# A change to a kernel

A Trainium2 kernel in raw Bass. Each change is traced through the code before it is run; then its result is given, and at the end why.

## The inputs

From the reference program:

~~~python
D_MODEL = 1024
BATCH = 1
SEQ = 128
DEPTH = 2
DEC_BATCH = 1
DEC_SEQ = 1024
PAST_LEN = 128
GRID_W = 64
HEAD_DIM = 64
D_POOL = D_MODEL // 4
D_ATTN = D_MODEL // 2
D_DELTA = D_MODEL // 4
D_MIX = D_POOL + D_ATTN + D_DELTA
POOL_WINDOWS = (2, 4, 8, 16)
N_POOL_GROUPS = 4
POOL_GROUP_DIM = D_POOL // N_POOL_GROUPS
N_Q_HEADS = D_ATTN // HEAD_DIM
N_KV_HEADS = 2
Q_PER_KV = N_Q_HEADS // N_KV_HEADS
D_KV = N_KV_HEADS * HEAD_DIM
N_DELTA_HEADS = D_DELTA // HEAD_DIM
CONV_K = 4
CHUNK = 64
Q_BLOCK = 128
ROPE_THETA = 10000.0
EPS = 1e-6
IN_WIDTHS = (D_POOL, D_POOL, D_ATTN, D_KV, D_KV, D_ATTN, 3 * D_DELTA, 2 * N_DELTA_HEADS, 2 * N_DELTA_HEADS, D_DELTA)
D_IN = sum(IN_WIDTHS)
kernel_name = "hybrid_pool_gqa_deltanet_diffusion_step"
~~~

The reference program's inputs, by name, type and shape:

~~~text
x_prompt: float32 [1, 128, 1024]
x_sample: float32 [1, 1024, 1024]
cache_attn_k: float32 [1, 2, 128, 2, 64]
cache_attn_v: float32 [1, 2, 128, 2, 64]
state_delta: float32 [1, 2, 2, 4, 64, 64]
c: float32 [1, 1024]
c_ctx: float32 [1024]
w_mod: float32 [2, 1024, 3072]
b_mod: float32 [2, 3072]
norm_pre: float32 [2, 1024]
norm_post: float32 [2, 1024]
w_in: float32 [2, 1024, 2832]
w_out: float32 [2, 1024, 1024]
pool_w: float32 [2, 4, 64, 64]
pool_scale: float32 [2, 256]
q_norm: float32 [2, 64]
k_norm: float32 [2, 64]
conv_w: float32 [2, 4, 768]
a_log: float32 [2, 2, 4]
dt_bias: float32 [2, 2, 4]
o_norm: float32 [2, 64]
~~~

## The kernel

This version passes the check below. Parts that the changes do not touch are left out, as marked.

~~~python
from contextlib import ExitStack
import math
import concourse.bass as bass
from concourse import mybir
F32 = mybir.dt.float32
F32R = mybir.dt.float32r
ALU = mybir.AluOpType
ACT = mybir.ActivationFunctionType
AX_X = mybir.AxisListType.X
AX_XY = mybir.AxisListType.XY
P = 128
DEPTH = 2
D = 1024
KD = D // P
N_LAT, N_CTX = 1024, 128
T = N_LAT + N_CTX
NT = T // P
CTX = NT - 1
GRP = 384
HD = 64
NQ, NKV, NDH = 8, 2, 4
# ... lines 22 to 28 left out
CHUNKS = [(O_DELTA, WC, "delta"), (O_DELTA + WC, WC, "delta"), (O_DELTA + 2 * WC, WC, "delta"),
# ... lines 30 to 38 left out
N_MASK = 6
LEVELS = 6
CHUNK = 64
HALF = CHUNK // 2
# ... lines 43 to 71 left out
        last = nc.tensor.matmul(out, a_lo(i), b_hi(i), start=False, stop=(i == n - 1))
    return last
def load_x(nc, io, eng, l, t, dst, done):
    src = io["x_prompt"][0] if t == CTX else io["x_sample"][0, t * P:t * P + P, :]
    if l:
        src = layer(io["y"], l - 1)[t * P:t * P + P, :]
    eng.dma_start(dst, src).then_inc(done, 16)
LOADS = ["x0", "x1", "x2", "x3", "w0", "w1", "x4", "x5", "x6", "i0", "w2", "x7", "x8", "w3", "i1"]
HEAD = ["x0", "x1", "x2", "x3", "w0", "x4", "w1", "c0", "x5", "x6", "c1", "w2", "x7", "x8", "c2", "w3", "c3"]
X_RING = 4
# ... lines 82 to 86 left out
def enter_memory(nc, m, l):
    with ExitStack() as ctx:
        def sb(name, shape, dt=F32):
            return ctx.enter_context(nc.sbuf_tensor(f"in_{name}_{l}", shape, dt))
        def both(name, shape):
            with nc.sbuf_tensor(f"in_{name}_{l}", shape, F32) as raw:
                pass
            return raw, sb(f"{name}_lo", shape, F32R)
# ... lines 95 to 128 left out
def enter(nc, io, m, l, ctx, v, before=None):
    sem = Sems(nc, ctx, f"in{l}")
# ... lines 131 to 160 left out
        sem(n) for n in ("cleared", "csil_done", "mod_mm", "mod_copied", "mod_turned"))
    summed, root, scaled, x_turned, x_copied = (sem(n) for n in ("summed", "root", "scaled", "x_turned", "x_copied"))
# ... lines 163 to 173 left out
    ps, h_hi, z, zc, zu = m["ps"], v["h_hi"], m["z"], m["zc"], m["zu"]
# ... lines 175 to 194 left out
    def h_parts(g):
        cut = min(GRP * g + GRP, N_LAT)
# ... lines 197 to 202 left out
    def units(kind, cols, first=False):
# ... lines 204 to 209 left out
        return sum(len(units(kind, cols)) for _, cols, kind in CHUNKS[:i])
# ... lines 211 to 215 left out
    def loads_of(i):
        c0, cols, _ = CHUNKS[i]
# ... lines 218 to 223 left out
    def x_square(act, t):
        if l == 0:
            act.wait_ge(x_in[t % X_RING], 16 * (t // X_RING + 1))
            act.drain()
            src, junk = x[:, t % X_RING, :], sq
        else:
# ... lines 230 to 232 left out
            src, junk = before["y"][t % 2], xn[:]
        nc.scalar.activation(junk, src, ACT.Square, accum_out=ss[:, t:t + 1]).then_inc(summed, 1)
# ... lines 235 to 239 left out
    def x_scale(dve, t):
# ... lines 241 to 243 left out
        src = x[:, t % X_RING, :] if l == 0 else before["y"][t % 2]
        nc.vector.tensor_scalar(xn_tile(t), src, rsq[:, t:t + 1], None, ALU.mult).then_inc(scaled, 1)
    def x_scaled(eng, t):
        eng.wait_ge(scaled, t + 1)
    def x_turn(pe, t):
        pe.wait_ge(scaled, t + 1)
# ... lines 250 to 254 left out
    def x_copy(act, t):
        act.wait_ge(x_turned, t + 1)
        tk = slice(P * t, P * t + P)
        nc.scalar.activation(h_raw(slice(0, KD), tk), x_banks(t), ACT.Copy).then_inc(x_copied, 1)
# ... lines 259 to 262 left out
            last = nc.vector.tensor_scalar(h_raw(k, tk), h_raw(k, tk), m["scale"][:, l, k, c:c + 1],
                                           m["shift"][:, l, k, c:c + 1], ALU.mult, ALU.add)
# ... lines 265 to 267 left out
    def vector_loads(sp):
        sp.dma_start(m["rows"][:], layer(io["rows"], l).partition_broadcast(P)).then_inc(rows_in, 16)
# ... lines 270 to 273 left out
    def first_split(dve):
# ... lines 275 to 278 left out
        nc.vector.tensor_tensor(lo[:], raw[:], hi[:].bitcast(F32), ALU.subtract).then_inc(lo_done, 1)
    def sync(sp):
        def weights(i):
# ... lines 282 to 285 left out
            for at, c0, cols in loads_of(i):
                sp.dma_start(wst[:, i % 2, :, at:at + cols], w_dram[:, :, c0:c0 + cols]).then_inc(w_in[i % 2], 16)
# ... lines 288 to 294 left out
        def gates(i):
            nonlocal stored
            c0, cols, kind = CHUNKS[i]
# ... lines 298 to 302 left out
        if l == 0:
            sp.dma_start(cond, io["cond"]).then_inc(cond_in, 16)
            sp.dma_start(m["cols"][:], io["cols"].rearrange("l p c -> p l c")).then_inc(vec_in, 16)
            for name in LOADS:
                i = int(name[1])
                if name[0] == "x":
                    if i >= X_RING:
                        sp.wait_ge(scaled, i - X_RING + 1)
# ... lines 311 to 317 left out
            sp.wait_ge(scaled, NT)
# ... lines 319 to 343 left out
        for c in range(2):
            sp.dma_start(io["gc_rows"][c].rearrange("t x i -> (t x) i"),
                         gc_rows[:, CHUNK * c:CHUNK * c + CHUNK]).then_inc(rows_out, 16)
# ... lines 347 to 432 left out
    def vector(dve, last_half=None):
        def split(i):
# ... lines 435 to 441 left out
            nc.vector.tensor_tensor(lo, raw, hi.bitcast(F32), ALU.subtract).then_inc(lo_done, 1)
# ... lines 443 to 521 left out
        def low_part(g, k):
            tk = slice(GRP * g, GRP * g + GRP)
            dve.wait_ge(h_high, KD * g + k + 1)
            nc.vector.tensor_tensor(h_low(k, tk), h_raw(k, tk), h_hi[:, k, tk].bitcast(F32),
                                    ALU.subtract).then_inc(h_done, 1)
        def next_columns(n):
# ... lines 528 to 530 left out
            src = ps[:, 7, 0:2 * KD].rearrange("p (j c) -> p j c", c=2)
            dst = m["shift"][:, i] if part == 0 else mod[:]
            nc.vector.tensor_tensor(dst, src, bias, ALU.add).then_inc(columns_read, 1)
# ... lines 534 to 538 left out
                nc.vector.scalar_tensor_tensor(out=m["scale"][:, i], in0=mod[:], scalar=1.0, in1=w, op0=ALU.add, op1=ALU.mult)
# ... lines 540 to 557 left out
            nc.vector.scalar_tensor_tensor(out=m["scale"][:, 0], in0=mod[:], scalar=1.0,
                                           in1=m["npre"][0].unsqueeze(2).broadcast_to([P, KD, 2]), op0=ALU.add, op1=ALU.mult)
# ... lines 560 to 621 left out
    def tensor(pe):
# ... lines 623 to 710 left out
        for i, (c0, cols, kind) in enumerate(CHUNKS):
# ... lines 712 to 718 left out
            for a, g in units(kind, cols, i == 0):
                if n >= NB:
                    pe.wait_ge(emptied, n - NB + 1)
                if kind == "tokens":
                    rows = slice(P * a, P * a + P)
# ... lines 724 to 726 left out
                else:
                    mc = min(P, cols)
                    ch, tk = slice(P * a, P * a + mc), slice(GRP * g, GRP * g + GRP)
# ... lines 730 to 736 left out
    def scalar(act):
        def extra(n):
# ... lines 739 to 749 left out
            elif n == decay0 + 1:
# ... lines 751 to 756 left out
                for c in range(2):
                    for half in range(2):
                        src = ps[64 * half:64 * half + 64, 7, 72 + 72 * c:144 + 72 * c]
                        last = nc.scalar.activation(
                            m["egl"][64 * half:64 * half + 64, c].rearrange("p t d h -> p (t d h)"),
                            src.rearrange("p (x two) -> p x two", two=2)[:, :, half], ACT.Exp)
                last.then_inc(decay_act, 1)
            elif n == decay0 + 2:
                act.wait_ge(rows_mm, 1)
                nc.scalar.activation(gc_rows[:], ps[0:NT * 8, 6, 0:P], ACT.Copy).then_inc(rows_done, 1)
            elif turn0 <= n < turn0 + NT:
                t = n - turn0
                act.wait_ge(turned, t + 1)
                nc.scalar.activation(conv_tile(t, slice(0, 4)), ps[:, 6, :].rearrange("p (b c) -> p b c", c=P), ACT.Copy)
                nc.scalar.activation(conv_tile(t, slice(4, 6)), ps[:, 7, 0:256].rearrange("p (b c) -> p b c", c=P),
                                     ACT.Copy).then_inc(tok_copied, 1)
        def high_part(g, k):
            tk = slice(GRP * g, GRP * g + GRP)
            act.wait_ge(modulated, KD * g + k + 1)
            nc.scalar.activation(h_hi[:, k, tk], h_raw(k, tk), ACT.Copy).then_inc(h_high, 1)
        if l == 0:
            act.dma_start(m["rows"][:], layer(io["rows"], l).partition_broadcast(P)).then_inc(rows_in, 16)
# ... lines 779 to 794 left out
        else:
# ... lines 796 to 809 left out
            nc.scalar.activation(hi[:, :, 0:WC], raw[:, :, 0:WC], ACT.Copy).then_inc(w1_high, 1)
# ... lines 811 to 814 left out
        for i, (c0, cols, kind) in enumerate(CHUNKS):
            for a, g in units(kind, cols, i == 0):
                act.wait_ge(product, n + 1)
                src = ps[:, ring(n), :]
                if kind == "tokens":
                    last = nc.scalar.activation(z[:, a, c0 - O_Q:c0 - O_Q + WC], src[:, 0:WC], ACT.Copy)
                    if cols > WC:
                        last = nc.scalar.activation(m["ba"][:, a, :], src[:, WC:cols], ACT.Copy)
                    last.then_inc(emptied, 1)
                elif kind == "gate":
                    if gates >= 3:
                        act.wait_ge(g_out[gates % 3], 16 * (gates // 3))
                    nc.scalar.activation(gate[:, gates % 3, :], src[:, 0:GRP], ACT.Silu).then_inc(emptied, 1)
                    gates += 1
                else:
# ... lines 830 to 833 left out
                    last = nc.scalar.activation(dst[:, b, col:col + lat], src[:, 0:lat], ACT.Copy)
                    if lat < GRP:
                        last = nc.scalar.activation(dst[:, b, 2 * pad + N_LAT:2 * pad + T], src[:, lat:GRP], ACT.Copy)
# ... lines 837 to 843 left out
TURN = [("x1", 0), ("uw0", -1), ("gb", 1), ("y1", 0), ("uw1", -1), ("x2", 0), ("kq", 1), ("ex", 1), ("y2", 0),
        ("gpq0", -1), ("x3", 0), ("gram", 1), ("y3", 0), ("gpq1", -1), ("x4", 0), ("y4", 0), ("t00", 1),
        ("x5", 0), ("t01", 1), ("y5", 0), ("au", -1)]
# ... lines 847 to 854 left out
POOL_BANKS = (0, 1, 2, 3, 6, 7)
# ... lines 856 to 868 left out
def mix_and_project(nc, io, m, l, more):
    with ExitStack() as ctx:
        sem = Sems(nc, ctx, f"delta{l}")
        def sb(name, shape):
            return place_in.enter_context(nc.sbuf_tensor(f"delta_{name}_{l}", shape, F32))
        def both(name, shape):
            return [sb(f"{name}{d}", shape) for d in range(2)]
# ... lines 876 to 879 left out
        S = both("S", [P, S_CTX + 1, 2, HD])
        place_in = turn_memory
        KQ = sb("KQ", [P, 2, 4, P])
        GB = sb("GB", [P, 3, 2, 4 * CHUNK])
        D = both("D", [P, 2, 2, CHUNK])
        EK = sb("EK", [P, 2, 3 * 8 * CHUNK + 2 * 4 * HD])
# ... lines 886 to 893 stand in the diff
        turn_memory.close()
        scan_memory.close()
        ps, local, of = m["ps"], m["local"], m["of"]
        zc, zu = m["zc"], m["zu"]
        kgn = [m["zz"][:, 6 * CW + 8 * HD * d:6 * CW + 8 * HD * (d + 1)].rearrange("p (j h e) -> p j h e", j=2, h=4) for d in range(2)]
        def token_blocks(t, blocks):
            return zc[:, blocks, cv_col(t):cv_col(t) + P]
        def gqp(d, t):
            x = token_blocks(t, slice(0, 6)) if d == 0 else gq1[:, t]
            return x.rearrange("p (c x) (n e) -> p c x n e", c=2, n=2)
# ... lines 904 to 911 stand in the diff
            [sem(f"{n}{d}") for d in range(2)] for n in
            ("x_mm", "x_out", "y_mm", "y_out", "uw_mm", "uw_out", "gqp_mm", "gq_out", "p_out", "s_mm", "s_done"))
        s_in, state_out_done = sem("s_in"), sem("state_out")
        pool_mm, pool_out = sem("pool_mm"), sem("pool_out")
        attn = attention(nc, io, m, l, ctx, attn_memory, au_out, o_out, state_out_done)
        attn_memory.close()
        of_memory.close()
        out = project_out(nc, io, m, l, ctx, attn, more)
        nxt = enter(nc, io, m, l + 1, ctx, more, out) if more else None
# ... lines 921 to 926 stand in the diff
            m, s = CHUNK // 2 ** i, 2 ** i
            return (local[:, L_LEVEL + LEVELS * d + i, :].rearrange("p (m s) -> p m s", s=s).unsqueeze(1)
                    .broadcast_to([P, 2, m, s]))
        def later(x, i, d):
            return x.rearrange("p (m two s) -> p m two s", two=2, s=2 ** i)[:, :, 1 - d]
        def earlier(x, i, d):
            return x.rearrange("p (m two s) -> p m two s", two=2, s=2 ** i)[:, :, d]
# ... lines 934 to 937 left out
        def by_block(x, i):
            return x.rearrange("p (m s) -> p m s", s=2 ** i)
        def flat(x):
            return x.rearrange("p h i -> p (h i)")
        def heads(bank, off=0):
            return ps[:, bank, off:off + 4 * CHUNK].rearrange("p (h e) -> p h e", e=CHUNK)
# ... lines 944 to 949 left out
        def beside(a, b):
            return bass.AP(tensor=a.tensor, offset=a.offset, ap=[list(a.ap[0]), [b.offset - a.offset, 2], [1, CHUNK]])
        with nc.Block() as block:
            @block.sync
            def _(sp):
                def row_terms(j):
                    if j >= 3:
                        sp.wait_ge(gb_add, 2 * (j - 2))
                    for c in range(2):
                        sp.dma_start(GB[rows(c), j % 3], io["gc_rows"][c, turn_tile(j)].rearrange("x i -> (x i)")
                                     .partition_broadcast(CHUNK)).then_inc(gb_in[j % 3], 16)
# ... lines 961 to 977 left out
            @block.gpsimd
            def _(pool):
                for d in range(2):
                    last = nc.gpsimd.memset(S[d][:, 0], 0.0)
# ... lines 982 to 989 stand in the diff
                    if j >= 2:
                        pool.wait_ge(gqp_mm[d], j - 1)
                    def by(x):
                        return (x[:, t, 4 * d:4 * d + 4].rearrange("p (b h) -> p b h", h=2).unsqueeze(3)
                                .broadcast_to([P, 2, 2, HD]))
                    def split(x):
                        return x[d][:, jj].rearrange("p (b h) e -> p b h e", h=2)
                    q, k = (token_blocks(t, slice(2 * i, 2 * i + 2)).rearrange("p b (h e) -> p b h e", e=HD) for i in range(2))
                    nc.gpsimd.tensor_tensor(split(kgn), k, by(m["neg"]), ALU.mult)
                    nc.gpsimd.tensor_tensor(split(kdb), k, by(m["ekd"]), ALU.mult)
                    nc.gpsimd.tensor_tensor(split(qg), q, by(m["eg"]), ALU.mult).then_inc(scaled, 1)
                def diagonal(j, d):
                    if j >= 2:
                        pool.wait_ge(p_out[d], j - 1)
                    nc.gpsimd.tensor_tensor(
                        diag[d][:, j % 2], local[:, L_ID, :].unsqueeze(1).unsqueeze(1).broadcast_to([P, 2, 2, CHUNK]),
                        m["egl"][:, :, turn_tile(j), d, :].unsqueeze(3).broadcast_to([P, 2, 2, CHUNK]),
                        ALU.mult).then_inc(diag_done, 1)
                def mask_level(j, i):
                    for d in range(2):
                        if j >= 1:
                            pool.wait_ge(x_mm[d], 5 * (j - 1) + i)
                        nc.gpsimd.tensor_tensor(by_pair(later(flat(ML[d][:, i - 1]), i, d)),
                                                later_pairs(EA[d][:, j % 3, :, 0].rearrange("p a n i -> p a (n i)"), i, d),
                                                level_mask(i, d), ALU.mult).then_inc(ml_done, 1)
                def first_level(j):
                    for d in range(2):
# ... lines 1017 to 1019 left out
                        nc.gpsimd.tensor_tensor(pairs(TR[d][:, j % 2, 1]), EA[d][:, j % 3, :, 0], first_mask(d), ALU.mult)
                    pool.drain()
                    for d in range(2):
                        r0 = TR[d][:, j % 2, 1]
                        nc.gpsimd.tensor_tensor(r0, local[:, L_ID, :].unsqueeze(1).broadcast_to([P, 4, CHUNK]), r0,
                                                ALU.subtract).then_inc(r0_done, 1)
                first_level(0)
                mask_level(0, 1)
                pool.wait_ge(pool_mm, 6)
                for j in range(STEPS):
                    mask_level(j, 2)
                    scale_tokens(j, 0)
                    mask_level(j, 3)
                    scale_tokens(j, 1)
# ... lines 1034 to 1040 stand in the diff
                attn["gpsimd"](pool)
                out["gpsimd"](pool, nxt)
                if nxt:
# ... lines 1044 to 1054 stand in the diff
                    U, W = UW[d][:, 0], UW[d][:, 1]
                    tiles = [(c, par) for par in range(2) for c in range(2)]
                    def out(c, par, x, n):
                        return ps[rows(par), 6 + c, P * x + CHUNK * n:P * x + CHUNK * n + CHUNK]
                    for n in range(2):
                        for c, par in tiles:
                            r, h = rows(c), 2 * n + par
                            nc.tensor.matmul(beside(out(c, par, 0, n), out(c, par, 2, n)), W[r, h, :],
                                             beside(EA[d][r, j % 3, par, 1, n, :], kdb[d][r, jj, h, :]), start=True, stop=True,
                                             skip_group_check=True)
                        for c, par in tiles:
                            r, h = rows(c), 2 * n + par
                            nc.tensor.matmul(out(c, par, 0, n), qg[d][r, jj, h, :], local[r, L_ID, :], start=False, stop=True,
                                             skip_group_check=True)
                        for c, par in tiles:
                            r, h = rows(c), 2 * n + par
                            last = nc.tensor.matmul(out(c, par, 1, n), kdb[d][r, jj, h, :], U[r, h, :], start=True, stop=True,
                                                    skip_group_check=True)
                    return last
                def phase(j, name):
                    t, jj = turn_tile(j), j % 2
# ... lines 1076 to 1081 left out
                    elif name == "gram":
                        pe.wait_ge(kq_out, j + 1)
                        for n in range(2):
                            for c in range(2):
                                for par in range(2):
                                    tk = slice(CHUNK * c, CHUNK * c + CHUNK)
                                    last = nc.tensor.matmul(
                                        ps[rows(c), 4 + par, 0:2 * P].rearrange("p (x y) -> p x y", x=2)[:, :, CHUNK * n:CHUNK * n + CHUNK],
                                        KQ[rows(par), jj, n, tk], KQ[rows(par), jj, n::2, tk], start=True, stop=True,
                                        skip_group_check=True)
                        last.then_inc(gram_mm, 1)
                    elif name[0] == "x":
                        i = int(name[1])
# ... lines 1095 to 1105 stand in the diff
                            pe.wait_ge(x_out[d], 5 * j + i)
                            if i >= 2:
                                pe.wait_ge(r_out[d], 4 * j + i - 1)
# ... lines 1109 to 1119 stand in the diff
                        pe.wait_ge(y_out[d], 5 * j + 5)
                        pe.wait_ge(scaled, 2 * j + d + 1)
                        if j >= 1:
                            if d == 0:
# ... lines 1124 to 1126 left out
                        def factor(r, h):
                            return TR[d][r, jj, 1, place(h), :]
                        for h in range(NDH):
                            for c in range(2):
                                r = rows(c)
                                v = token_blocks(t, 4 + h // 2)[r, HD * (h % 2):HD * (h % 2) + HD]
                                last = nc.tensor.matmul(ps[r, 6 + d, :].rearrange("p (x h e) -> p x h e", x=2, h=4)[:, :, h, :],
                                                        factor(r, h), beside(v, kgn[d][r, jj, h, :]), start=True, stop=True)
# ... lines 1135 to 1143 left out
                    elif name == "au":
                        pe.wait_ge(p_out[1], j + 1)
                        for h in range(NDH):
                            for d in range(2):
                                for c in range(2):
                                    r = rows(c)
                                    last = nc.tensor.matmul(heads(6)[r, h, :], EA[d][r, j % 3, h % 2, 1, h // 2, :], UW[d][r, 0, h, :],
# ... lines 1151 to 1153 left out
                for n in range(2 * (T // GRP)):
# ... lines 1155 to 1157 left out
                    bank = POOL_BANKS[n]
                    lat = min(GRP, N_LAT - GRP * g)
                    last = nc.tensor.matmul(ps[:, bank, 0:lat], m["poolw"][:, b, :], zu[:, b, UPAD + GRP * g:UPAD + GRP * g + lat],
                                            start=True, stop=True)
                    if lat < GRP:
                        last = nc.tensor.matmul(ps[:, bank, lat:GRP], m["poolw"][:, b, :], zu[:, b, 2 * UPAD + N_LAT:2 * UPAD + T],
                                                start=True, stop=True)
                    last.then_inc(pool_mm, 1)
                pe.wait_ge(pool_out, 6)
                delta_order(phase, ("kq", "gram"))
                def scan(s, d):
                    t, c = scan_chunk(s, d)
                    if s == 0:
                        pe.wait_ge(zeroed, 1)
# ... lines 1172 to 1175 left out
                    for n in range(2):
                        for par in range(2):
                            r = rows(par)
                            last = nc.tensor.matmul(ps[r, d, CHUNK * n:CHUNK * n + CHUNK], gqp(d, t)[r, c, 2, n, :], S[d][r, s, n, :],
                                                    start=True, stop=True, skip_group_check=True)
                    last.then_inc(s_mm[d], 1)
                def output(t):
# ... lines 1183 to 1186 left out
                    for n in range(2):
                        for d in range(2):
                            for c in range(2):
                                for par in range(2):
                                    r = rows(par)
                                    last = nc.tensor.matmul(ps[rows(c), b + par, CHUNK * n:CHUNK * n + CHUNK],
# ... lines 1193 to 1209 left out
            def _(act):
                def copy(dst, src, done):
                    nc.scalar.activation(dst, src, ACT.Copy).then_inc(done, 1)
                def phase(j, name):
                    t, jj = turn_tile(j), j % 2
                    if name == "kq":
                        act.wait_ge(kq_mm, j + 1)
                        copy(KQ[:, jj], ps[:, 4, :].rearrange("p (x c) -> p x c", c=P), kq_out)
                    elif name == "ex":
                        for d in range(2):
                            act.wait_ge(gb_add, 2 * j + d + 1)
                            nc.scalar.activation(D[d][:], D[d][:], ACT.Exp).then_inc(d_exp, 1)
# ... lines 1222 to 1231 stand in the diff
                        copy(UW[d][:], ps[:, 6 + d, :].rearrange("p (x h e) -> p x h e", x=2, h=4), uw_out[d])
                    elif name in ("gpq0", "gpq1"):
                        d = int(name[3])
                        act.wait_ge(gqp_mm[d], j + 1)
                        out = token_blocks(t, slice(0, 6)) if d == 0 else gq1[:, t]
                        copy(out.rearrange("p (c x) y -> p c x y", c=2)[:, :, 0:2],
                             ps[:, 6:8, 0:2 * P].rearrange("p c (x y) -> p c x y", y=P), gq_out[d])
                    elif name == "au":
                        act.wait_ge(au_mm, j + 1)
                        copy(of[:, t, :], ps[:, 6, 0:256], au_out)
                def pooled(n):
                    act.wait_ge(pool_mm, n + 1)
                    nc.scalar.activation(m["pbr"][:, n // 3, GRP * (n % 3):GRP * (n % 3) + GRP], ps[:, POOL_BANKS[n], 0:GRP], ACT.Copy,
                                         scale=m["psc"][l][:, n // 3:n // 3 + 1]).then_inc(pool_out, 1)
                nc.scalar.activation(warm[:], m["ident"][:, 0:1], ACT.Exp)
                phase(0, "kq")
                for n in range(2):
                    pooled(n)
                phase(0, "ex")
                for n in range(2, 6):
                    pooled(n)
                delta_order(phase, ("kq", "ex"))
                attn["scalar"](act, out, nxt)
                if nxt:
                    nxt["scalar"](act)
            @block.vector
            def _(dve):
                def phase(j, name):
                    t, jj = turn_tile(j), j % 2
                    if name == "gb":
# ... lines 1262 to 1264 left out
                        for d in range(2):
                            nc.vector.tensor_tensor(mixed(D[d][:]), GB[:, j % 3, d].rearrange("p (h i) -> p h i", i=CHUNK),
                                                    m["cmix"][:, t, 4 * d:4 * d + 4].unsqueeze(2).broadcast_to([P, 4, CHUNK]), ALU.add)
                        dve.drain()
                        for d in range(2):
                            nc.vector.tensor_tensor(mixed(D[d][:]), mixed(D[d][:]),
                                                    local[:, L_NEG + d, :].unsqueeze(1).broadcast_to([P, 4, CHUNK]),
                                                    ALU.add).then_inc(gb_add, 1)
                    elif name == "gram":
                        dve.wait_ge(gram_mm, j + 1)
                        for d in range(2):
                            dve.wait_ge(d_exp, 2 * j + d + 1)
                            nc.vector.tensor_tensor(
                                EA[d][:, j % 3].rearrange("p a x n i -> p a x (n i)"),
                                ps[:, 4:6, 0:2 * P].rearrange("p a (x c) -> p a x c", c=P),
                                D[d][:].rearrange("p a n i -> p a (n i)").unsqueeze(2).broadcast_to([P, 2, 2, P]),
                                ALU.mult).then_inc(ea_out, 1)
                    elif name[0] == "y":
                        i = int(name[1])
                        for d in range(2):
# ... lines 1285 to 1291 stand in the diff
                    elif name in ("t00", "t01"):
                        d = int(name[2])
                        dve.wait_ge(r0_done, 2 * j + d + 1)
                        nc.vector.transpose(TR[d][:, jj, 0], TR[d][:, jj, 1]).then_inc(t0_out, 1)
                    elif name in ("gpq0", "gpq1"):
                        d = int(name[3])
                        dve.wait_ge(gq_out[d], j + 1)
# ... lines 1299 to 1304 stand in the diff
                    if s < SCAN:
                        for d in range(2):
                            t, c = scan_chunk(s, d)
                            dve.wait_ge(s_mm[d], s + 1)
# ... lines 1309 to 1364 left out
def attention(nc, io, m, l, ctx, memory, au_out, o_out, state_out_done):
    sem = Sems(nc, ctx, f"attn{l}")
# ... lines 1367 to 1378 left out
        sem(n) for n in ("ones_done", "k_high", "k_split", "k_turned", "k_act", "k_copied", "q_high"))
# ... lines 1380 to 1385 left out
    ps, z, br, of = m["ps"], m["z"], m["br"], m["of"]
# ... lines 1387 to 1418 left out
    def turned_columns(rows, p):
        return ps[rows, 7, :] if p == 0 else ps[rows, 7, :].rearrange("p (h c) -> p h c", h=2)
# ... lines 1421 to 1439 left out
    def keys_of(j):
        if 2 * j + 1 < KT_CTX - 1:
            found = [(slice(2 * j, 2 * j + 2), z[:, 2 * j:2 * j + 2, 512:640])]
        else:
            found = [(slice(KT_CTX - 1, KT_CTX), ck[:].unsqueeze(1)), (slice(KT_CTX, KT_CTX + 1), z[:, CTX:CTX + 1, 512:640])]
# ... lines 1445 to 1465 left out
    def gpsimd(pool):
        def split(p, i):
# ... lines 1468 to 1478 left out
            nc.gpsimd.tensor_tensor(blocks(ql[:, n % 4, :, 0:HD], p), q, blocks(qhh[:, n % 4, :, 0:HD], p),
                                    ALU.subtract).then_inc(q_split, 1)
# ... lines 1481 to 1527 left out
    def scalar(act, out, nxt):
        def copied(what, dst, src, scale=1.0):
            is_turned(act, *what)
            nc.scalar.activation(dst, src, ACT.Copy, scale=scale).then_inc(turn_copied, 1)
# ... lines 1532 to 1547 left out
        def exponentials(n):
            for e in range(2):
# ... lines 1550 to 1552 left out
                nc.scalar.activation(pr[:, n % 4, e], ps[:, e, :], ACT.Exp, scale=HD ** -0.5).then_inc(p_done, 1)
# ... lines 1554 to 1564 left out
        def keys_turned(j):
            act.wait_ge(k_turned, j + 1)
            nc.scalar.activation(KH[:, :, 256 * j:256 * j + 256], ps[:, K_BANKS[j], :].rearrange("p (g c) -> p g c", g=2),
                                 ACT.Copy).then_inc(k_act, 1)
        def keys_copied(j):
            act.wait_ge(k_act, j + 1)
            nc.scalar.activation(KO[0:HD, :, 256 * j:256 * j + 256], KH[0:HD, :, 256 * j:256 * j + 256],
                                 ACT.Copy).then_inc(k_copied, 1)
# ... lines 1573 to 1636 left out
    def tensor(pe, out, nxt):
        def work(item):
# ... lines 1639 to 1648 left out
            elif item[0] == "max":
                _, p, i, blk = item
                n, g = call_number[p, i, blk], i if p == 0 else PAIRS[p][1]
                bank = call_bank(n)
# ... lines 1653 to 1731 left out
    def vector(dve, out, nxt):
        def maximum(p, i, blk):
            n, a = call_number[p, i, blk], ASKS.index((p, i))
            bank = call_bank(n)
# ... lines 1736 to 1744 left out
        def work(item):
# ... lines 1746 to 1752 left out
            elif item[0] == "norm":
# ... lines 1754 to 1760 left out
                else:
                    for g in range(2):
                        rows = slice(HD * g, HD * g + HD)
# ... lines 1764 to 1832 left out
def project_out(nc, io, m, l, ctx, attn, more):
    sem = Sems(nc, ctx, f"out{l}")
    def sb(name, shape, dt=F32):
        return ctx.enter_context(nc.sbuf_tensor(f"out_{name}_{l}", shape, dt))
    def both(name, shape):
        with nc.sbuf_tensor(f"out_{name}_{l}", shape, F32) as raw:
            pass
        return raw, sb(f"{name}_lo", shape, F32R)
# ... lines 1841 to 1857 left out
    x_in, y_out = ([sem(f"{n}{i}") for i in range(2)] for n in ("x_in", "y_out"))
# ... lines 1859 to 1861 left out
    product, summed, root, scaled, added = (sem(n) for n in ("product", "summed", "root", "scaled", "added"))
    ps, br = m["ps"], m["br"]
# ... lines 1864 to 1878 left out
    def last_stores(sp):
        for i in range(2):
            sp.wait_ge(added, NT + i)
            sp.dma_start(layer(io["y"], l)[P * (NT - 1):P * NT, 512 * i:512 * i + 512],
                         y[(NT - 1) % 2][:, 512 * i:512 * i + 512]).then_inc(y_out[(NT - 1) % 2], 16)
    def stored(sp):
        for i in range(2):
            sp.wait_ge(y_out[i], 16 * ((NT + 1 - i) // 2) + (16 if i == (NT - 1) % 2 else 0))
# ... lines 1887 to 1892 left out
    def last_but_one_scaled(eng):
        eng.wait_ge(scaled, NT - 1)
    def sync(sp, nxt):
# ... lines 1896 to 1905 left out
        for t in range(NT):
# ... lines 1907 to 1909 left out
            if t >= 1:
                sp.wait_ge(added, t)
                sp.dma_start(layer(io["y"], l)[P * (t - 1):P * t, :], y[(t - 1) % 2]).then_inc(y_out[(t - 1) % 2], 16)
# ... lines 1913 to 1919 left out
    def branches_high(act, k):
        if k == 0:
            attn["first_columns_gated"](act)
        nc.scalar.activation(b_early[:, k], branch(k)[:, COLS[0]], ACT.Copy).then_inc(high, 1)
    def branches_low(dve, k):
        dve.wait_ge(high, k + 1)
        nc.vector.tensor_tensor(branch_low(k, COLS[0]), branch(k)[:, COLS[0]], b_early[:, k].bitcast(F32),
                                ALU.subtract).then_inc(low, 1)
    def weights_high(act, k):
        act.wait_ge(w_in[k], 16)
        nc.scalar.activation(w_high_part(k), w_raw(k), ACT.Copy).then_inc(w_high, 1)
    def weights_low(dve, k):
        dve.wait_ge(w_high, k + 1)
        nc.vector.tensor_tensor(w_low(k), w_raw(k), w_high_part(k).bitcast(F32), ALU.subtract).then_inc(w_split, 1)
    def grow_copy(act, q):
        c, i = divmod(q, 4)
        act.wait_ge(spread, q + 1)
        nc.scalar.activation(grow[:, c, 256 * i:256 * i + 256], ps[:, 3, 256 * (q % 2):256 * (q % 2) + 256],
                             ACT.Copy).then_inc(grow_done, 1)
    def scalar(act, copy_last_sum, nxt):
        def late_high(k):
            if k == 3:
                attn["all_gated"](act)
            nc.scalar.activation(b_late[:, k], branch(k)[:, COLS[1]], ACT.Copy).then_inc(high, 1)
        def squares(t):
            act.wait_ge(product, t + 1)
            if t >= 2:
                act.wait_ge(y_out[t % 2], 16 * (t // 2))
# ... lines 1948 to 1972 left out
    def gpsimd(pool, nxt):
        for t in range(NT):
# ... lines 1975 to 1981 left out
            if t < NT - 1:
                pool.wait_ge(scaled, t + 1)
# ... lines 1984 to 1987 left out
    def vector(dve, normalize_last, nxt):
        def scale(t):
            dve.wait_ge(root, t + 1)
            c = 1 if t == CTX else 0
            nc.vector.scalar_tensor_tensor(out=y[t % 2], in0=banks(t), scalar=rs[:, t:t + 1], in1=grow[:, c, :],
                                           op0=ALU.mult, op1=ALU.mult).then_inc(scaled, 1)
# ... lines 1994 to 2007 left out
        for n, k in enumerate(LATE_ORDER):
            dve.wait_ge(high, KD + n + 1)
            nc.vector.tensor_tensor(branch_low(k, COLS[1]), branch(k)[:, COLS[1]], b_late[:, k].bitcast(F32),
                                    ALU.subtract).then_inc(low, 1)
# ... lines 2012 to 2036 left out
    def tensor(pe, last_sum, nxt):
# ... lines 2038 to 2047 left out
        for t in range(NT):
            if t >= 2:
                pe.wait_ge(scaled, t - 1)
# ... lines 2051 to 2074 left out
def build(nc, io):
    with ExitStack() as ctx:
# ... lines 2077 to 2079 left out
        masks = m["masks"] = sb("masks", [P, N_MASK, P])
        m["ident"] = masks[:, M_ID, :]
        m["mhalf"] = sb("mhalf", [P, 96])
        m["ps"] = ctx.enter_context(nc.psum_tensor("ps", [P, 8, 512], F32))
# ... lines 2084 to 2089 left out
        cols, rows = m["cols"], m["rows"]
# ... lines 2091 to 2108 left out
        with nc.Block() as block:
            @block.sync
            def _(sp):
                sp.dma_start(masks[:], io["masks"]).then_inc(const_in, 16)
# ... lines 2113 to 2144 left out
def shape_constants():
# ... lines 2146 to 2148 left out
    masks = [j == i, same & (j <= i), same & (j >= i)]
    masks += [(j < 64) & (i >= 0), (j >= 64) & (i >= 0), (j % 32 == i) & (i < 2)]
    masks = np.stack(masks, axis=1).astype(np.float32)
    j, i = np.arange(P)[:, None] % CHUNK, np.arange(CHUNK)[None, :]
    local = [j == i, np.where(j <= i, 0.0, -1e30), np.where(j >= i, 0.0, -1e30)]
    for d in range(2):
        for n in range(LEVELS):
# ... lines 2156 to 2158 left out
            later = np.arange(CHUNK) % (2 * s) // s == 1 - d
# ... lines 2160 to 2174 left out
def kernel(x_prompt, x_sample, cache_attn_k, cache_attn_v, state_delta, c, c_ctx, w_mod, b_mod, norm_pre, norm_post,
# ... lines 2176 to 2196 left out
    io = {n: nc.dram_tensor(f"in_{n}", v.shape, mybir.dt.from_np(v.dtype), kind="ExternalInput").ap() for n, v in arrays.items()}
    outs = {"y": (DEPTH, T, D), "new_k": (DEPTH, P, NKV * HD), "new_v": (DEPTH, P, NKV * HD),
            "new_state": (DEPTH, 2 * NDH * HD, HD)}
    for n, shape in outs.items():
        io[n] = nc.dram_tensor(f"out_{n}", shape, F32, kind="ExternalOutput").ap()
    io["gates"] = nc.dram_tensor("gates", (KD, P, T), F32, kind="Internal").ap()
    io["gc_rows"] = nc.dram_tensor("gc_rows", (2, NT, 8, CHUNK), F32, kind="Internal").ap()
# ... lines 2204 to 2209 left out
~~~

## The check

Each version is built for the chip and then run in the instruction-level simulator with its race detector on. The run must end, and the outputs must be finite and agree with the reference within bounds. A version can fail by a data race, a semaphore race, a deadlock, NaN or inf, wrong values, a read of memory that it has not written, or a refusal by the build. The simulator fills memory that was never written with NaN and refuses most reads of bytes that still belong to an earlier tile.

## Change 1, to the kernel above

~~~diff
--- before.py
+++ after.py
@@ -886,8 +886,7 @@
         EA = [EK[:, d, 0:24 * CHUNK].rearrange("p (j a x n i) -> p j a x n i", j=3, a=2, x=2, n=2) for d in range(2)]
         kdb = [EK[:, d, 24 * CHUNK:].rearrange("p (j h e) -> p j h e", j=2, h=4) for d in range(2)]
         TR = both("TR", [P, 2, 2, 4, CHUNK])
-        X, XL = both("X", [P, 4, HALF]), both("XL", [P, 4, CHUNK])
-        ML = both("ML", [P, LEVELS - 1, 4, CHUNK])
+        X, ML = both("X", [P, 4, HALF]), both("ML", [P, LEVELS - 2, 4, CHUNK])
         qg = both("qg", [P, 2, 4, HD])
         UW = both("UW", [P, 2, 4, HD])
         diag = both("diag", [P, 2, 2, 2, CHUNK])
@@ -904,8 +903,8 @@
         gb_in = [sem(f"gb_in{i}") for i in range(3)]
         kq_mm, kq_out, gram_mm, ea_out = sem("kq_mm"), sem("kq_out"), sem("gram_mm"), sem("ea_out")
         gb_add, d_exp, r0_done, t0_out = sem("gb_add"), sem("d_exp"), sem("r0_done"), sem("t0_out")
-        ml_done, scaled, diag_done, zeroed, xl_zeroed = (
-            sem(n) for n in ("ml_done", "scaled", "diag_done", "zeroed", "xl_zeroed"))
+        ml_done, scaled, diag_done, zeroed, y_zeroed = (
+            sem(n) for n in ("ml_done", "scaled", "diag_done", "zeroed", "y_zeroed"))
         au_mm, au_out, o_mm, o_out = sem("au_mm"), sem("au_out"), sem("o_mm"), sem("o_out")
         r_out = [sem(f"r_out{d}") for d in range(2)]
         x_mm, x_out, y_mm, y_out, uw_mm, uw_out, gqp_mm, gq_out, p_out, s_mm, s_done = (
@@ -921,6 +920,8 @@
         warm = ctx.enter_context(nc.sbuf_tensor(f"warm_{l}", [P, 1], F32))
         def rows(c):
             return slice(CHUNK * c, CHUNK * c + CHUNK)
+        def half_rows(c, b):
+            return slice(CHUNK * c + HALF * b, CHUNK * c + HALF * b + HALF)
         def first_mask(d):
             return local[:, L_LEVEL + LEVELS * d, :].unsqueeze(1).unsqueeze(1).broadcast_to([P, 2, 2, CHUNK])
         def level_mask(i, d):
@@ -982,8 +983,6 @@
                 last.then_inc(zeroed, 1)
                 for d in range(2):
                     nc.gpsimd.memset(ML[d][:], 0.0)
-                    last = nc.gpsimd.memset(XL[d][:], 0.0)
-                last.then_inc(xl_zeroed, 1)
                 pool.drain()
                 def scale_tokens(j, d):
                     t, jj = turn_tile(j), j % 2
@@ -1034,7 +1033,6 @@
                     mask_level(j, 4)
                     for d in range(2):
                         diagonal(j, d)
-                    mask_level(j, 5)
                     if j + 1 < STEPS:
                         first_level(j + 1)
                         mask_level(j + 1, 1)
@@ -1044,11 +1042,20 @@
                     nxt["gpsimd"](pool)
             @block.tensor
             def _(pe):
-                def half_products(bank, i, lhs, rhs):
+                def block_products(bank, i, lhs, rhs):
                     for h in range(NDH):
                         for c in range(2):
-                            out = by_block(ps[rows(c), bank, HALF * h:HALF * h + HALF], i)
-                            last = nc.tensor.matmul(out, lhs(rows(c), h), rhs(rows(c), h), start=True, stop=True)
+                            for b in range(2):
+                                r, n = half_rows(c, b), HALF * h + HALF // 2 * b
+                                out = by_block(ps[r, bank, n:n + HALF // 2], i)
+                                last = nc.tensor.matmul(out, lhs(r, h, slice(HALF * b, HALF * b + HALF)),
+                                                        rhs(r, h, b), start=True, stop=True)
+                    return last
+                def last_level(bank, to, lhs, rhs):
+                    for h in range(NDH):
+                        for c in range(2):
+                            last = nc.tensor.matmul(ps[half_rows(c, to), bank, 4 * HALF + HALF * h:5 * HALF + HALF * h],
+                                                    lhs(half_rows(c, 1 - to), h), rhs(half_rows(c, 1 - to), h), start=True, stop=True)
                     return last
                 def gqp_products(j, d):
                     jj = j % 2
@@ -1095,11 +1102,19 @@
                         for d in range(2):
                             if i == 1:
                                 pe.wait_ge(t0_out, 2 * j + d + 1)
+                                if j == 0:
+                                    pe.wait_ge(y_zeroed, 1)
                             else:
                                 pe.wait_ge(y_out[d], 5 * j + i - 1)
-                            pe.wait_ge(ml_done, 2 * (5 * j + i - 1) + d + 1)
-                            half_products(d, i, lambda r, h: ML[d][r, i - 1, h, :],
-                                          lambda r, h: earlier(TR[d][r, jj, 0, h, :], i, d)).then_inc(x_mm[d], 1)
+                            cut = slice(HALF * d, HALF * d + HALF)
+                            if i < 5:
+                                pe.wait_ge(ml_done, 2 * (4 * j + i - 1) + d + 1)
+                                last = block_products(d, i, lambda r, h, cols: ML[d][r, i - 1, h, cols],
+                                                      lambda r, h, b: earlier(TR[d][r, jj, 0, h, HALF * b:HALF * b + HALF], i, d))
+                            else:
+                                last = last_level(d, 1 - d, lambda r, h: EA[d][r, j % 3, h // 2, 0, h % 2, HALF * (1 - d):HALF * (2 - d)],
+                                                  lambda r, h: TR[d][r, jj, 0, h, cut])
+                            last.then_inc(x_mm[d], 1)
                     elif name[0] == "y":
                         i = int(name[1])
                         for d in range(2):
@@ -1109,11 +1124,11 @@
                             elif j >= 1:
                                 pe.wait_ge(y_out[d], 5 * j)
                             if i < 5:
-                                last = half_products(2 + d, i, lambda r, h: TR[d][r, jj, 1, h, :],
-                                                     lambda r, h: by_block(X[d][r, h, :], i))
+                                last = block_products(2 + d, i, lambda r, h, cols: TR[d][r, jj, 1, h, cols],
+                                                      lambda r, h, b: by_block(X[d][r, h, HALF // 2 * b:HALF // 2 * b + HALF // 2], i))
                             else:
-                                last = half_products(2 + d, i, lambda r, h: XL[d][r, h, :],
-                                                     lambda r, h: later(TR[d][r, jj, 1, h, :], i, d))
+                                last = last_level(2 + d, d, lambda r, h: X[d][r, h, :],
+                                                  lambda r, h: TR[d][r, jj, 1, h, HALF * (1 - d):HALF * (2 - d)])
                             last.then_inc(y_mm[d], 1)
                     elif name in ("uw0", "uw1"):
                         d = int(name[2])
@@ -1222,10 +1237,14 @@
                     elif name[0] == "x":
                         for d in range(2):
                             act.wait_ge(x_mm[d], 5 * j + int(name[1]))
-                            src = ps[:, d, 0:4 * HALF].rearrange("p (h e) -> p h e", e=HALF)
-                            if name == "x5" and j == 0:
-                                act.wait_ge(xl_zeroed, 1)
-                            copy(XL[d][:, :, HALF * d:HALF * d + HALF] if name == "x5" else X[d][:], src, x_out[d])
+                            if name == "x5":
+                                for c in range(2):
+                                    r = half_rows(c, 1 - d)
+                                    last = nc.scalar.activation(X[d][r], ps[r, d, 4 * HALF:8 * HALF]
+                                                                .rearrange("p (h e) -> p h e", e=HALF), ACT.Copy)
+                                last.then_inc(x_out[d], 1)
+                            else:
+                                copy(X[d][:], ps[:, d, 0:4 * HALF].rearrange("p (h e) -> p h e", e=HALF), x_out[d])
                     elif name in ("uw0", "uw1"):
                         d = int(name[2])
                         act.wait_ge(uw_mm[d], j + 1)
@@ -1285,7 +1304,8 @@
                             dve.wait_ge(y_mm[d], 5 * j + i)
                             whole = TR[d][:, jj, 0 if i < 5 else 1]
                             x = earlier(flat(whole), i, d) if i < 5 else later(flat(whole), i, d)
-                            nc.vector.tensor_tensor(x, x, by_block(ps[:, 2 + d, 0:4 * HALF], i), ALU.subtract).then_inc(y_out[d], 1)
+                            nc.vector.tensor_tensor(x, x, by_block(ps[:, 2 + d, (0 if i < 5 else 4 * HALF):][:, 0:4 * HALF], i),
+                                                    ALU.subtract).then_inc(y_out[d], 1)
                             if i < 5:
                                 dve.wait_ge(y_out[d], 5 * j + i)
                                 nc.vector.transpose(TR[d][:, jj, 1], whole).then_inc(r_out[d], 1)
@@ -1299,6 +1319,11 @@
                         dve.wait_ge(diag_done, 2 * j + d + 1)
                         nc.vector.tensor_tensor(gqp(d, t)[:, :, 2], ps[:, 6:8, 2 * P:3 * P].rearrange("p c (n e) -> p c n e", e=HD),
                                                 diag[d][:, jj], ALU.add).then_inc(p_out[d], 1)
+                dve.wait_ge(pool_out, 6)
+                for d in range(2):
+                    nc.vector.memset(ps[:, d, 0:4 * HALF], 0.0)
+                    last = nc.vector.memset(ps[:, 2 + d, 0:8 * HALF], 0.0)
+                last.then_inc(y_zeroed, 1)
                 delta_order(phase)
                 n_out = 0
                 for s in range(SCAN + 1):
~~~

### Trace

1. The hunks in order.
- Allocation: XL is dropped, ML shrinks from 5 to 4 levels, and X stays [P, 4, 32]. SBUF use shrinks.
- Semaphores: `xl_zeroed` becomes `y_zeroed`.
- `half_rows(c, b)`: 32-partition slices starting at 0, 32, 64 and 96.
- Pool setup: the XL memsets and the `xl_zeroed` increment go.
- Pool loop: `mask_level(j, 5)` goes.
- PE helpers: `half_products` becomes `block_products` (32-row contraction, 16 output columns) and `last_level` (columns 128 to 255 of the bank).
- PE "x": `ml_done` counts change, `y_zeroed` is awaited at j = 0, and level 5 reads EA directly.
- PE "y": the same helpers, with level 5 reading X.
- ACT "x": x5 copies one 32-row half per c into X.
- DVE "y": y5 reads ps columns 128 to 255 of bank 2+d.
- DVE prologue: `dve.wait_ge(pool_out, 6)`, memsets on banks 0 to 3, an increment of `y_zeroed`, then `delta_order(phase)`.

2. Allocation and names. XL appears in no printed line after the diff, because its memset, its x5 copy and its y5 operand are all replaced. ML is indexed by i-1 with i from 1 to 4, which gives 0 to 3 and fits LEVELS - 2 = 4. The removed `xl_zeroed` had one wait, in ACT x5, and that wait is removed too.

3. ML counts. Pool now issues levels 1 to 4 per j for two d each, so 8 increments per j. For j = 0, i = 1, d = 0 the wait is 2*(0)+0+1 = 1. For j = 0, i = 4, d = 1 it is 2*3+2 = 8. For j = 1, i = 1, d = 0 it is 2*4+1 = 9, the first increment of the next turn. Pool's WAR wait `x_mm[d], 5 * (j - 1) + i` still matches five x phases per turn. The counts agree.

4. Shapes in `block_products`. With HALF = 32, n = 32h + 16b and the output has 16 columns. `by_block` at i = 4 has s = 16, m = 1. The rhs is `earlier` of 32 columns, with m two s = 1, 2, 16, giving 16 columns. At i = 1 it is m = 8, s = 2 on both sides. lhs is [32 partitions, 32 columns], so M = 32 matches the output's 32 rows. Operand and output starts are 0/32/64/96, which the Trainium skill's tensor engine page allows as tile positions.

5. Do different row tiles write one bank and quadrant at once? In `block_products` the contraction rows and the output rows are the same quadrant, so each quadrant has one row tile. In `last_level` quadrant `to` is fed only from quadrant 1-to of the same c. Between x4 and x5 stands `pe.wait_ge(y_out[d], 5 * j + i - 1)`, and y4 itself waited for x_out, so x4 is complete. No clash appears there.

6. Unwritten halves. X is copied whole from `ps[:, d, 0:4 * HALF]`, yet the matmuls write only columns 16b of rows b. The other columns keep what the memset put there. `start=True` clears bits and not data, so zeros survive, and x5 writes only columns 128 and up. For y5 the rows of quadrant 1-d in columns 128 to 255 come from the memset over `0:8 * HALF`. The intent is sound provided the memset runs.

7. EA index in x5. TR and ML use slot order: `first_level` writes pairs(TR) from `EA[..., :, 0]` with a outer and n inner, so slot h is a = h//2, n = h%2. The new `EA[d][r, j % 3, h // 2, 0, h % 2, ...]` follows this slot order, and TR and X are indexed by the same slot. For d = 0 the contraction rows are block 0, the lhs columns 32:64 and the output rows block 1; `half_rows(c, 1 - d)` in ACT's copy is the same block. In y5, `last_level(2 + d, d, ...)` contracts over block 1-d, the rows that copy wrote. These agree.

8. The DVE prologue. Who raises `pool_out` to 6, and what must happen first? The increments are in ACT's `pooled(n)`, one each, six calls. ACT's printed order is:
- `phase(0, "kq")`
- `for n in range(2): pooled(n)`, so pool_out reaches 2
- `phase(0, "ex")`
- `for n in range(2, 6): pooled(n)`, for pool_out 3 to 6.

"ex" at j = 0 begins with `act.wait_ge(gb_add, 2 * j + d + 1)`, so gb_add must be at least 1, then at least 2.

9. Who raises gb_add? Only the DVE "gb" phase carries `.then_inc(gb_add, 1)`. It runs from `delta_order(phase)`. In the new code `dve.wait_ge(pool_out, 6)` stands before `delta_order(phase)`, and between the vector block's `def phase` and this wait no call of `phase` is printed: the function body ends with the gpq branch and the wait follows at once. The left-out lines 1262 to 1264 lie inside the "gb" branch, so they are not executed earlier.

10. Running it by hand. PE does kq(0) and the six pooling matmuls, so pool_mm goes to 6, then stops at `pe.wait_ge(pool_out, 6)`. ACT copies kq, does pooled(0) and pooled(1), with pool_out = 2, then waits for gb_add >= 1 with gb_add = 0. DVE waits for pool_out >= 6 with pool_out = 2. Each queue takes its instructions in order, so ACT cannot pass to pooled(2) and DVE cannot pass to gb. The cycle is ACT ex(0) to DVE gb(0) to pool_out 6 to ACT pooled(2..5).

11. Could another source break the cycle? `pool_out` and `gb_add` are created in `mix_and_project`; SP waits on gb_add only, and Pool waits on pool_mm. No printed line outside `pooled` increments pool_out. Previously DVE went directly into gb(0), needing no pool_out, which let ACT's ex(0) finish. The cycle therefore holds on every schedule, and the first layer already meets it.

12. Remaining places. The memsets are fp32 writes to PSUM by VectorE, which is legal. PE's `y_zeroed` wait at j = 0 would order them before x1. ACT's x5 copies use 32-partition slices at legal starts, and `ps[:, 2 + d, (4 * HALF):][:, 0:4 * HALF]` has 128 columns, as `by_block` needs. No build refusal is visible.

13. Weighing. The arithmetic, counts and layouts of the new block products hold as far as the printed lines show. The certain fault is the prologue wait on `pool_out` 6 ahead of gb(0), while ACT holds four of the six increments behind ex(0), which needs gb(0). The stop comes before any x phase runs, so no value or race fault in the new products is reached first. The forecast is a hang in the first layer.

Verdict before the run: it deadlocks (chance of passing: 3 in 100).

### Result

The version deadlocked.

~~~text
DeadlockException: Deadlock detected!
simulate(): machine quiescent with 25 timeline(s) still parked — deadlock:
  core 0 I-12554: parked on SemWait { wait: SyncWait { sync_type: semaphore, id: 163, ant_name: Some("delta0_gb_add"), wait_mode: sem_ge_imm, wait_value: Some(1), wait_reg: None }, receive_overhead_ns: 8 }
  core 0 I-13913: parked on SemWait { wait: SyncWait { sync_type: semaphore, id: 203, ant_name: Some("delta0_pool_out"), wait_mode: sem_ge_imm, wait_value: Some(6), wait_reg: None }, receive_overhead_ns: 7 }
[cut]
~~~

## Trying a fix

Steps 8 to 10 found it: "delta0_gb_add" >= 1 is ACT's ex(0), "delta0_pool_out" >= 6 fits the prologue wait of DVE. The memsets must follow gb(0) and all pool copies, yet precede x1(0), so they go into t00(0), which x1(0) awaits anyway.

~~~diff
--- before.py
+++ after.py
@@ -1312,4 +1312,10 @@
                     elif name in ("t00", "t01"):
                         d = int(name[2])
+                        if j == 0 and d == 0:
+                            dve.wait_ge(pool_out, 6)
+                            for b in range(2):
+                                nc.vector.memset(ps[:, b, 0:4 * HALF], 0.0)
+                                last = nc.vector.memset(ps[:, 2 + b, 0:8 * HALF], 0.0)
+                            last.then_inc(y_zeroed, 1)
                         dve.wait_ge(r0_done, 2 * j + d + 1)
                         nc.vector.transpose(TR[d][:, jj, 0], TR[d][:, jj, 1]).then_inc(t0_out, 1)
@@ -1320,9 +1326,4 @@
                         nc.vector.tensor_tensor(gqp(d, t)[:, :, 2], ps[:, 6:8, 2 * P:3 * P].rearrange("p c (n e) -> p c n e", e=HD),
                                                 diag[d][:, jj], ALU.add).then_inc(p_out[d], 1)
-                dve.wait_ge(pool_out, 6)
-                for d in range(2):
-                    nc.vector.memset(ps[:, d, 0:4 * HALF], 0.0)
-                    last = nc.vector.memset(ps[:, 2 + d, 0:8 * HALF], 0.0)
-                last.then_inc(y_zeroed, 1)
                 delta_order(phase)
                 n_out = 0
~~~

By t00(0) DVE has run gb(0) and gram(0), so ACT can finish ex(0) and the remaining pool copies, and `pool_out` reaches 6 without further help from DVE. PE then finds both `t0_out` and `y_zeroed`. The count stays at one increment per layer and no memory is added. The risk is a second fault in the never-run block products, such as the kept zeros in PSUM or the reuse of X after y5; the printed lines support both. Chance of passing: 77 in 100.

The patched version passed the check.

The run confirms that the wait cycle is gone; no chip run was made. The patch cures it and keeps the change, but the t00(0) transposes now wait for the pool copies. "must follow gb(0) and all pool copies" asks too much: `POOL_BANKS` puts `pooled(0)` to `pooled(3)` on banks 0 to 3, so a count of 4 suffices. That gb(0) precedes t00(0) rests on the left-out `delta_order`. The "gram" phase at j = 0 is another place.

## Why change 1 failed

The rule comes from the code: a wait cannot be met by increments queued behind a wait on something that the same engine produces only later. Before the change Pool zeroed XL, and DVE had no wait on `pool_out` ahead of `delta_order(phase)`. The Trainium skill's PSUM page makes the ScalarE and VectorE queues strict FIFO, so a chip would hang too.

The trace in hindsight. The forecast was right, by the true cause. Steps 8 to 10 decided it, and they hold but for one count that does not touch the argument. Step 10 says "six pooling matmuls", but the loop has six groups, each with one `pool_mm` increment. The two groups with `lat < GRP` issue two matmuls each, which makes eight.

Step 7 states that `pairs(TR)` has "a outer and n inner", but the definition of `pairs` is not printed, so that part was a guess. Step 10's "PE does kq(0)" also rests on left-out lines. The patched version keeps the EA, X and TR indexing, so its run supports steps 3, 4 and 7 for the simulator.

Step 6 treats the zeros of banks 0 and 1 like those of banks 2 and 3. The y products up to level 4 read in X only the columns that matmuls wrote, and level 5 reads the rows that the x5 copy wrote whole. The zeros that reach TR are those of banks 2 and 3. The DVE subtraction takes all 128 partitions and 128 columns, so it includes them at levels 1 to 4 as well as at level 5. Step 5 tests row tiles by quadrant only. The Trainium skill's PSUM page also quotes AWS that different row tiles may not access one bank at once, and that chip question is not run. The runs showed no second fault.

To carry over. When a wait is added to an engine's queue, list every increment it needs and check that none is queued behind a wait that depends, directly or through other engines, on something that this engine produces only after the new wait.
